# Bidirectional delta-rule and Fourier mixer block with gated feed-forward

A Trainium2 kernel in Tile, and a series of changes to it. Each change is traced through the code, then its result is given.

The kernel projects the input with float32r high and low parts, runs twelve head pairs of a bidirectional chunked delta-rule recurrence plus a Fourier branch, and then applies the output projection, normalisation, a gated feed-forward stage and a second normalisation. For each pair, `prepare` builds the decays with two masked scans. `invert` then solves thirty-two unit-triangular 32x32 systems on Pool, redistributing data over partitions through the DRAM tiles `md` and `td`, and `recur` walks four chunks in both directions. Every call is recorded in `Program`, which derives `preds` from overlapping tile regions, estimates start times and issues the calls in order of those times. The framework adds the semaphore waits for the dependencies it tracks, and each `Ring` reuses a fixed set of SBUF or PSUM tiles.

## The inputs

The reference program's inputs, by name, type and shape:

~~~text
x: float32 [1, 256, 2048]
w_in: float32 [1, 2048, 5600]
mu_shift: float32 [1, 5088]
w_up_f: float32 [1, 64, 1536]
w_up_b: float32 [1, 64, 1536]
w0_f: float32 [1, 1536]
w0_b: float32 [1, 1536]
a_up_f: float32 [1, 64, 1536]
a_up_b: float32 [1, 64, 1536]
a0_f: float32 [1, 1536]
a0_b: float32 [1, 1536]
g_up: float32 [1, 224, 1536]
k_k: float32 [1, 1536]
k_a: float32 [1, 1536]
r_k: float32 [1, 24, 64]
lnx_g: float32 [1, 1536]
lnx_b: float32 [1, 1536]
w_out: float32 [1, 2048, 2048]
ln1_g: float32 [1, 2048]
ln1_b: float32 [1, 2048]
w_ffn_gate: float32 [1, 2048, 5632]
w_ffn_up: float32 [1, 2048, 5632]
w_ffn_down: float32 [1, 5632, 2048]
ln2_g: float32 [1, 2048]
ln2_b: float32 [1, 2048]
~~~

## The kernel

This version passes the check below.

~~~python
import heapq
import math
from contextlib import ExitStack, contextmanager
import numpy as np
import concourse.bass as bass
import concourse.tile as tile
from concourse import mybir
F32 = mybir.dt.float32
F32R = mybir.dt.float32r
AF = mybir.ActivationFunctionType
OP = mybir.AluOpType
PSUM = bass.MemoryType.PSUM
D = 2048
S = 256
KD = D // 128
FW = 512
RW = 1536
NPAIR = RW // 128
DFF = 5632
FT = DFF // 128
ALPHA = 2.0 ** 0.25
LN_EPS = 1e-5
GN_EPS = 64e-5
C1 = -0.5 * math.exp(-0.5)
T_W, T_A, T_G0, T_G1 = 0, 1, 2, 3
T_F = 4
T_R = 8
T_K = 20
T_V = 32
NT = 44
V_MU = 0
V_W0F = 44
V_W0B = V_W0F + 12
V_A0F = V_W0B + 12
V_A0B = V_A0F + 12
V_KK = V_A0B + 12
V_KA = V_KK + 12
V_RK = V_KA + 12
V_LG = V_RK + 12
V_LB = V_LG + 12
V_G1 = V_LB + 12
V_B1 = V_G1 + 16
NV = V_B1 + 16
def view(t, off, dims, parts=None):
    base = t if parts is None else t[parts[0]:parts[1]]
    return bass.AP(tensor=base.tensor, offset=base.offset + off, ap=[list(base.ap[0])] + [list(d) for d in dims])
class Queue:
    def __init__(self, prog, name, engine):
        self.prog, self.name, self.engine = prog, name, engine
    def __getattr__(self, method):
        return lambda *a, **k: self.prog.add(self, method, a, k)
class Program:
    def __init__(self, nc):
        self.nc = nc
        self.ops, self.tiles, self.bias = [], {}, 0
        self.act, self.dve, self.pool = Queue(self, "act", nc.scalar), Queue(self, "dve", nc.vector), Queue(self, "pool", nc.gpsimd)
        self.pe, self.sp = Queue(self, "pe", nc.tensor), Queue(self, "sp", nc.sync)
    @contextmanager
    def ahead(self, n):
        self.bias, old = n, self.bias
        yield
        self.bias = old
    @staticmethod
    def region(ap):
        dims, t = [list(d) for d in ap.ap], ap.tensor
        if str(t._space) == "MemoryType.PSUM" or bass.MemoryType.PSUM in str(t._space):
            step = dims[0][0]
            p0 = ap.offset // step
            return sum(1 << q for q in range(p0 // 32, (p0 + dims[0][1] - 1) // 32 + 1)), 1
        if "SB" not in str(t._space):
            return 1, 1
        width = 1
        for n in t.shape[1:]:
            width *= n
        p0, f0 = divmod(ap.offset, width)
        quads = sum(1 << q for q in range(p0 // 32, (p0 + dims[0][1] - 1) // 32 + 1))
        free = sorted(([abs(s), n, s] for s, n in dims[1:] if n > 1 and s), key=lambda d: d[0])
        f0 += sum(s * (n - 1) for _, n, s in free if s < 0)
        mask = 1
        for s, n, _ in free:
            if s == 1 and mask == 1:
                mask = (1 << n) - 1
                continue
            m = 0
            for j in range(n):
                m |= mask << (j * s)
            mask = m
        return quads, mask << f0
    @staticmethod
    def count(ap):
        n = 1
        for _, k in list(ap.ap)[1:]:
            n *= k
        return n
    def cost(self, eng, method, outs, ins, k, args):
        n = max(self.count(x) for x in outs + ins)
        psum = any(bass.MemoryType.PSUM in str(x.tensor._space) for x in outs + ins if hasattr(x.tensor, "_space"))
        ptrs = sum(1 for x in ins if self.count(x) == 1) if n > 1 else 0
        if eng == "pe":
            n, m = self.count(outs[0]), self.count(ins[0])
            if ins[0].dtype == F32R:
                return max(107, n / 2.4 + 3)
            if method == "transpose":
                return 109 if m == 128 and ins[0].ap[0][1] == 128 else 56
            return max(m, n) * 4 / 2.4 * (1.0 if max(m, n) > 64 else 0.76) if m != 32 else 30
        if eng == "act":
            return 50 + 0.833 * n + 93 * ptrs + (40 if not psum else 0)
        if eng == "pool":
            return (40 if method == "memset" else 130) + (0.9 if method == "memset" else 2.15) * n + 150 * ptrs
        if eng == "sp":
            return max(500, 4 * self.count(outs[0]) * list(outs[0].ap)[0][1] / 360)
        if method == "reciprocal":
            return 65 + 6.5 * n
        half = method in ("tensor_copy", "tensor_scalar") and not psum
        return 65 + (0.52 if half else 1.04) * n + 60 * ptrs
    def add(self, queue, method, args, kw):
        aps = [x for x in list(args) + list(kw.values()) if hasattr(x, "tensor") and hasattr(x, "ap")]
        outs = [kw["out"]] if "out" in kw else aps[:1]
        ins = [x for x in aps if x is not outs[0]]
        eng = queue.name
        op = len(self.ops)
        preds = {}
        for x, write in [(x, False) for x in ins] + [(x, True) for x in outs]:
            t = x.tensor
            if not hasattr(t, "_space"):
                continue
            quads, mask = self.region(x)
            log = self.tiles.setdefault(t.name, [])
            keep = []
            for o, q, m, w in log:
                if (w or write) and q & quads and m & mask:
                    preds[o] = max(preds.get(o, 0), 1)
                    if write and not q & ~quads and not m & ~mask:
                        continue
                keep.append((o, q, m, w))
            keep.append((op, quads, mask, write))
            self.tiles[t.name] = keep
        preds.pop(op, None)
        table = None
        if method == "activation":
            f = args[2] if len(args) > 2 else kw.get("func")
            table = {AF.Sqrt: "sqrt", AF.Silu: "silu", AF.Exp: "exp", AF.Tanh: "exp"}.get(f)
        self.ops.append(dict(q=queue, method=method, args=args, kw=kw, preds=list(preds), cost=self.cost(eng, method, outs, ins, kw, args),
                             prio=op - self.bias, table=table))
    LAT = {"act": (143, 131, 159, 270, 124), "dve": (128, 127, 155, 256, 120), "pool": (75, 74, 102, 250, 67),
           "pe": (197, 200, 200, 0, 190), "sp": (1900, 1900, 1900, 2000, 1900)}
    def flush(self):
        ops = self.ops
        succs, missing, ready = [[] for _ in ops], [0] * len(ops), [0.0] * len(ops)
        for n, o in enumerate(ops):
            missing[n] = len(o["preds"])
            for p in o["preds"]:
                succs[p].append(n)
        names = ["act", "dve", "pool", "pe", "sp"]
        free = dict.fromkeys(names, 0.0)
        waiting, able = {e: [] for e in names}, {e: [] for e in names}
        start, table = [0.0] * len(ops), None
        for n, o in enumerate(ops):
            if not missing[n]:
                heapq.heappush(waiting[o["q"].name], (0.0, n))
        left, busy = len(ops), dict.fromkeys(names, 0.0)
        while left:
            best = None
            for e in names:
                w, a = waiting[e], able[e]
                while w and w[0][0] <= free[e]:
                    r, n = heapq.heappop(w)
                    heapq.heappush(a, (ops[n]["prio"], n))
                t = free[e] if a else (w[0][0] if w else None)
                if t is not None and (best is None or t < best[0]):
                    best = (t, e)
            t, e = best
            if not able[e]:
                free[e] = t
                continue
            _, n = heapq.heappop(able[e])
            o = ops[n]
            c = o["cost"]
            if e == "act" and o["table"] not in (None, table):
                c, table = c + 1300, o["table"]
            start[n], free[e] = t, t + c
            busy[e] += c
            left -= 1
            for s in succs[n]:
                ready[s] = max(ready[s], t + c + self.LAT[e][names.index(ops[s]["q"].name)])
                missing[s] -= 1
                if not missing[s]:
                    heapq.heappush(waiting[ops[s]["q"].name], (ready[s], s))
        self.length, self.busy, self.start = max(free.values()), busy, start
        for n in sorted(range(len(ops)), key=lambda n: (start[n], n)):
            o = ops[n]
            getattr(o["q"].engine, o["method"])(*o["args"], **o["kw"])
        self.ops, self.tiles = [], {}
class Ring:
    def __init__(self, pool, name, shape, n, dt=F32):
        self.tiles, self.at = [pool.tile(shape, dt, name=f"{name}{j}", tag=f"{name}{j}", bufs=1) for j in range(n)], 0
    def next(self):
        self.at += 1
        return self.tiles[(self.at - 1) % len(self.tiles)]
HEAD = ((0, 64), (64, 128))
INCL = (0, [[261, 2], [65, 4], [1, 64]])
EXCL = (1, [[259, 2], [65, 4], [1, 64]])
AHEAD = 10 ** 6
def body(ctx, tc, i, out, report=None):
    nc = tc.nc
    pr = Program(nc)
    act, dve, pool, pe, sp = pr.act, pr.dve, pr.pool, pr.pe, pr.sp
    ctx.enter_context(tc.manual_schedule())
    consts = ctx.enter_context(tc.tile_pool(name="consts", bufs=1))
    psum = ctx.enter_context(tc.tile_pool(name="psum", bufs=1, space=PSUM))
    dram = ctx.enter_context(tc.tile_pool(name="dram", bufs=1, space=bass.MemoryType.DRAM))
    mixer = ExitStack()
    raws = Ring(consts, "raw", [128, 1024], 3)
    his = Ring(consts, "hi", [128, 1024], 3, F32R)
    los = Ring(consts, "lo", [128, 1024], 3, F32R)
    mm, sc, ch = (Ring(psum, n, [128, 512], k) for n, k in (("mm", 2), ("sc", 2), ("ch", 3)))
    ybank = Ring(psum, "yb", [128, 512], 1)
    def weights(src):
        raw, hi, lo = raws.next(), his.next(), los.next()
        sp.dma_start(out=raw, in_=src)
        with pr.ahead(AHEAD):
            act.copy(hi, raw)
            dve.tensor_tensor(lo, raw, hi.bitcast(F32), op=OP.subtract)
        return hi, lo
    def const(name, shape):
        t = consts.tile(shape, F32, name=name)
        sp.dma_start(out=t, in_=i[name])
        return t
    vec = const("vec", [128, NV])
    ident = const("ident", [128, 128])
    ones2 = const("ones2", [128, 128])
    smask = const("smask", [128, 2, 128])
    rmask = const("rmask", [128, 260])
    eye4 = const("eye4", [128, 8, 32])
    hmu = consts.tile([128, 44], F32, name="hmu")
    omm = consts.tile([128, 44], F32, name="omm")
    dve.tensor_scalar(hmu, vec[:, V_MU:V_MU + 44], 0.5, None, op0=OP.mult)
    dve.tensor_scalar(omm, vec[:, V_MU:V_MU + 44], -1.0, 1.0, op0=OP.mult, op1=OP.add)
    hw0 = consts.tile([128, 48], F32, name="hw0")
    dve.tensor_scalar(hw0, vec[:, V_W0F:V_W0F + 48], 0.5, None, op0=OP.mult)
    hka = consts.tile([128, 12], F32, name="hka")
    omka = consts.tile([128, 12], F32, name="omka")
    dve.tensor_scalar(hka, vec[:, V_KA:V_KA + 12], 0.5, None, op0=OP.mult)
    dve.tensor_scalar(omka, vec[:, V_KA:V_KA + 12], -0.5, 1.0, op0=OP.mult, op1=OP.add)
    eps = consts.tile([128, 2], F32, name="eps")
    dve.memset(eps[:, 0:1], LN_EPS)
    dve.memset(eps[:, 1:2], GN_EPS)
    def col(base, j):
        return vec[:, base + j:base + j + 1]
    ws = Ring(consts, "w", [128, 2, 2, 4, 128], 2)
    mx = mixer.enter_context(tc.tile_pool(name="mx", bufs=1))
    mix = mx.tile([128, KD, S], F32, name="mix")
    xT = mx.tile([128, KD, 2 * S], F32R, name="xT")
    for q in range(4):
        raw = raws.next()
        sp.dma_start(out=raw, in_=i["xT"][q])
        v = raw.rearrange("p (k s) -> p k s", s=S)
        hi, lo = xT[:, 4 * q:4 * q + 4, 0:S], xT[:, 4 * q:4 * q + 4, S:2 * S]
        act.copy(hi, v)
        dve.tensor_tensor(lo, v, hi.bitcast(F32), op=OP.subtract)
    def project(wsrc, tl, src):
        acc = mm.next()
        for h in range(2):
            hi, lo = weights(wsrc[tl, h])
            for k in range(8):
                kk = h * 8 + k
                pe.matmul(acc, hi[:, k * 128:(k + 1) * 128], src[:, kk, :], start=kk == 0, stop=False)
                pe.matmul(acc[:, S:2 * S], lo[:, k * 128:(k + 1) * 128], src[:, kk, 0:S], start=False, stop=kk == 15)
        return acc
    def ring(name, shape, n):
        return Ring(mx, name, shape, n)
    evs, pms, pps = ring("ev", [128, S], 2), ring("pm", [128, S], 2), ring("pp", [128, S + 2], 2)
    pss = ring("ps", [128, S], 1)
    for t in pps.tiles:
        pool.memset(t[:, 0:S + 2:S + 1], 0.0)
    def evac(acc, dst):
        t = evs.next()
        act.copy(t, acc[:, S:2 * S])
        dve.tensor_tensor(dst, acc[:, 0:S], t, op=OP.add)
    def shifted(tl, dst):
        acc = project(i["w_in"], tl, xT)
        p, s, m = pps.next(), pss.next(), pms.next()
        evac(acc, p[:, 1:S + 1])
        dve.tensor_tensor(s, p[:, 0:S], p[:, 2:S + 2], op=OP.add)
        act.activation(m, p[:, 1:S + 1], AF.Copy, scale=omm[:, tl:tl + 1])
        dve.scalar_tensor_tensor(dst, s, hmu[:, tl:tl + 1], m, op0=OP.mult, op1=OP.add)
    lora = mx.tile([128, 4, S], F32, name="lora")
    for j, tl in enumerate((T_W, T_A, T_G0, T_G1)):
        shifted(tl, lora[:, j, :])
        if tl == T_W:
            act.activation(lora[:, j, :], lora[:, j, :], AF.Tanh)
        if tl >= T_G0:
            act.activation(lora[:, j, :], lora[:, j, :], AF.Tanh, scale=0.5)
            dve.tensor_scalar(lora[:, j, :], lora[:, j, :], 0.5, 0.5, op0=OP.mult, op1=OP.add)
    R = {n: ring(n, shape, k) for n, shape, k in (
        ("up", [128, 4, 128], 1), ("k", [128, S], 1), ("th", [128, 2, S], 1), ("ta", [128, 2, S], 1),
        ("e", [128, 2, 4, 65], 1), ("f", [128, 2, 4, 65], 1), ("dec", [128, 4, 2], 3), ("kd", [128, 2, S], 1),
        ("kx", [128, S], 1), ("sq", [128, S], 1), ("kk", [128, S], 1), ("hk", [128, S], 1), ("r", [128, S], 1),
        ("bs", [128, S], 1), ("xb", [128, 2, 4, 3, 64], 1), ("ar", [128, 2, 4, 3, 64], 2), ("bg", [128, 2 * S], 2),
        ("bk", [128, 2, 8, 64], 2), ("v", [128, S], 2), ("sv", [128, 4, 2, 2, 64], 2), ("wt", [128, 8, 64], 1),
        ("mt", [128, 32, 32], 1), ("tt", [128, 8, 32], 1), ("tmp", [128, 128], 1), ("tb", [128, 8, 32], 1),
        ("ti", [128, 8, 64], 2), ("t1", [128, 4, 32], 1), ("v1s", [128, 8, 32], 1), ("gs", [128, 128], 2),
        ("sd", [128, 2, 64], 2), ("bst", [128, 4, 6], 1), ("mv", [128, 4, 2], 1), ("rs", [128, 4], 1),
        ("yn", [128, 4, 64], 1), ("ym", [128, S], 1), ("bo", [128, S], 1))}
    md = [dram.tile([32, 32, 32], F32, name=f"md{j}") for j in range(2)]
    td = [dram.tile([32, 8, 4, 32], F32, name=f"td{j}") for j in range(2)]
    for t in R["ar"].tiles:
        pool.memset(t[64:128, :, :, 1, :], 0.0)
        pool.memset(t[0:64, :, :, 2, :], 0.0)
    for t in R["ti"].tiles:
        pool.memset(t, 0.0)
    def both(t):
        return t.rearrange("p (c t) -> p c t", t=64)[:, None].to_broadcast([128, 2, 4, 64])
    def split(t):
        return t.rearrange("p d (c t) -> p d c t", t=64)
    def prepare(p):
        up, k = R["up"].next(), R["k"].next()
        sp.dma_start(out=up, in_=i["lora_up"][p])
        shifted(T_K + p, k)
        th, ta = R["th"].next(), R["ta"].next()
        for d, (r0, r1) in enumerate(HEAD):
            z = sc.next()
            pe.matmul(z[:, 0:S], up[r0:r1, 0, :], lora[r0:r1, 0, :], start=True, stop=True)
            pe.matmul(z[:, S:2 * S], up[r0:r1, 1, :], lora[r0:r1, 1, :], start=True, stop=True)
            act.activation(th[:, d, :], z[:, 0:S], AF.Tanh, scale=0.5, bias=hw0[:, 12 * d + p:12 * d + p + 1])
            act.activation(ta[:, d, :], z[:, S:2 * S], AF.Tanh, scale=0.5, bias=hw0[:, 24 + 12 * d + p:25 + 12 * d + p])
        e, f, dec = R["e"].next(), R["f"].next(), R["dec"].next()
        ef, ff = e.rearrange("p d c t -> p d (c t)"), f.rearrange("p d c t -> p d (c t)")
        for j in range(2):
            pool.memset(view(e, 260 * j + 64 * (1 - j), [[65, 4]]), 0.0)
        dve.tensor_scalar(view(e, *INCL), split(th), C1, C1, op0=OP.mult, op1=OP.add)
        dve.tensor_tensor_scan(ff[:, 0, ::-1], rmask, ef[:, 0, ::-1], 0.0, op0=OP.mult, op1=OP.add)
        dve.tensor_tensor_scan(ff[:, 1, :], rmask, ef[:, 1, :], 0.0, op0=OP.mult, op1=OP.add)
        act.activation(e, f, AF.Exp)
        act.activation(f, f, AF.Exp, scale=-1.0)
        pool.tensor_copy(dec[:, :, 0], e[:, 0, :, 0])
        pool.tensor_copy(dec[:, :, 1], e[:, 1, ::-1, 64])
        kd, kx, sq, kk, hk = (R[n].next() for n in ("kd", "kx", "sq", "kk", "hk"))
        dve.tensor_scalar(kd, ta, hka[:, p:p + 1], omka[:, p:p + 1], op0=OP.mult, op1=OP.add)
        pool.tensor_tensor(kd, kd, k[:, None, :].to_broadcast([128, 2, S]), op=OP.mult)
        act.activation(kx, k, AF.Copy, scale=col(V_KK, p))
        act.activation(sq, kx, AF.Square)
        n2 = sc.next()
        pe.matmul(n2[:, 0:S], ones2, sq, start=True, stop=True)
        act.activation(sq, n2[:, 0:S], AF.Sqrt)
        dve.tensor_scalar(sq, sq, 1e-12, None, op0=OP.max)
        dve.reciprocal(sq, sq)
        dve.tensor_tensor(kk, kx, sq, op=OP.mult)
        dve.scalar_tensor_tensor(hk, kx, -0.5, sq, op0=OP.mult, op1=OP.mult)
        ar, xb = R["ar"].next(), R["xb"].next()
        dve.tensor_tensor(ar[:, :, :, 0, :], both(kk), view(f, *INCL), op=OP.mult)
        dve.scalar_tensor_tensor(ta, ta, 1.0, hk[:, None, :].to_broadcast([128, 2, S]), op0=OP.add, op1=OP.mult)
        dve.tensor_tensor(xb[:, :, :, 0, :], split(ta), view(e, *EXCL), op=OP.mult)
        pool.tensor_tensor(xb[:, :, :, 1, :], split(kd), view(e, *EXCL), op=OP.mult)
        act.copy(xb[64:128, :, :, 2, :], xb[64:128, :, :, 0, :])
        r, bs, bg = R["r"].next(), R["bs"].next(), R["bg"].next()
        shifted(T_R + p, r)
        for h, (a0, a1) in enumerate(HEAD):
            rb = r[a0:a1].rearrange("p (c t) -> p c t", t=64)[:, None].to_broadcast([64, 2, 4, 64])
            dve.tensor_tensor(ar[a0:a1, :, :, 1 + h, :], rb, view(f, *EXCL, parts=(a0, a1)), op=OP.mult)
        pool.tensor_tensor(bs, kd[:, 0, :], kd[:, 1, :], op=OP.add)
        dve.scalar_tensor_tensor(bs, bs, col(V_RK, p), r, op0=OP.mult, op1=OP.mult)
        bp = sc.next()
        pe.matmul(bp[:, 0:S], ones2, bs, start=True, stop=True)
        pe.matmul(bp[:, S:2 * S], up[0:112, 2, :], lora[0:112, 2, :], start=True, stop=False)
        pe.matmul(bp[:, S:2 * S], up[0:112, 3, :], lora[0:112, 3, :], start=False, stop=True)
        act.copy(bg, bp)
        w = ws.next()
        for d in (1, 0):
            for h, (a0, a1) in enumerate(HEAD):
                s = sc.next()
                for c in range(4):
                    xv = xb[a0:a1, d, c, h:h + 2, :].rearrange("p a b -> p (a b)")
                    av = ar[a0:a1, d, c, 0:2 + h:1 + h, :]
                    pe.matmul(s[:, c * 128:(c + 1) * 128], xv, av, start=True, stop=True)
                dve.tensor_tensor(w[:, d, h, :, :], s.rearrange("p (c t) -> p c t", t=128),
                                  smask[:, d:d + 1, :].to_broadcast([128, 4, 128]), op=OP.mult)
        return dict(dec=dec, ar=ar, bg=bg, w=w, xb=xb)
    def tokens(st):
        bk, xb = R["bk"].next(), st["xb"]
        for h, (a0, a1) in enumerate(HEAD):
            tp = sc.next()
            for d in range(2):
                for c in range(4):
                    q = d * 4 + c
                    xv = xb[a0:a1, d, c, h:h + 2, :].rearrange("p a b -> p (a b)")
                    pe.transpose(tp[:, q * 64:(q + 1) * 64], xv, ident[a0:a1, a0:a1])
            act.copy(bk[:, h, :, :].rearrange("p q c -> p (q c)"), tp)
        st["bk"] = bk
    def values(p, st):
        v, sv = R["v"].next(), R["sv"].next()
        shifted(T_V + p, v)
        vp = ch.next()
        for c in range(4):
            for h, (a0, a1) in enumerate(HEAD):
                b0, b1 = HEAD[1 - h]
                pe.matmul(vp[b0:b1, c * 64:(c + 1) * 64], v[a0:a1, c * 64:(c + 1) * 64], ident[a0:a1, a0:a1], start=True, stop=True)
        for h in range(2):
            b0, b1 = HEAD[1 - h]
            src = vp[b0:b1, 0:S].rearrange("p (c i) -> p c i", i=64)[:, :, None, :].to_broadcast([64, 4, 2, 64])
            act.copy(sv[b0:b1, :, :, h, :], src)
        st.update(v=v, sv=sv)
    def invert(p, st):
        w, ar = st["w"], st["ar"]
        wt, mt, tt, tmp, tb, ti, t1, v1s = (R[n].next() for n in ("wt", "mt", "tt", "tmp", "tb", "ti", "t1", "v1s"))
        mdp, tdp = md[p % 2], td[p % 2]
        for h, (a0, a1) in enumerate(HEAD):
            dve.transpose(wt[a0:a1, 4:8], w[a0:a1, 1, h, :, 0:64])
            act.copy(wt[a0:a1, 0:4], w[a0:a1, 0, h, :, 0:64])
        with pr.ahead(AHEAD):
            for h in range(2):
                for b in range(2):
                    a0, q = 64 * h + 32 * b, 16 * b + 8 * h
                    sp.dma_start(out=mdp[q:q + 8].rearrange("q s t -> s q t"), in_=wt[a0:a0 + 32, :, 32 * b:32 * b + 32])
            sp.dma_start(out=mt.rearrange("p s t -> p (s t)"), in_=mdp.rearrange("q s t -> q (s t)")[None].to_broadcast([4, 32, 1024]))
        act.copy(tt, eye4)
        for s in range(31):
            m, t = s // 4 + 1, 31 - s
            x = tmp[:, 0:m * t].rearrange("p (j t) -> p j t", t=t)
            pool.tensor_tensor(x, mt[:, s:s + 1, s + 1:32].to_broadcast([128, m, t]),
                               tt[:, 0:m, s:s + 1].to_broadcast([128, m, t]), op=OP.mult)
            pool.tensor_tensor(tt[:, 0:m, s + 1:32], tt[:, 0:m, s + 1:32], x, op=OP.add)
        with pr.ahead(AHEAD):
            for g in range(4):
                sp.dma_start(out=tdp[:, :, g, :], in_=tt[32 * g:32 * g + 32])
            for h in range(2):
                for b in range(2):
                    a0, q = 64 * h + 32 * b, 16 * b + 8 * h
                    sp.dma_start(out=tb[a0:a0 + 32], in_=tdp[q:q + 8].rearrange("q m g t -> (m g) q t"))
        v1, xo = ch.next(), ch.next()
        jobs = [(h, d) + ((64 * h, 64 * h + 32, 32, t1, 0) if d == 0 else (64 * h + 32, 64 * h, 0, tb, 4))
                for h in range(2) for d in range(2)]
        for h in range(2):
            p0, p1 = 64 * h, 64 * h + 32
            dve.transpose(t1[p0:p0 + 32], tb[p0:p0 + 32, 0:4, :])
            act.copy(ti[p0:p0 + 32, 0:4, 0:32], tb[p0:p0 + 32, 0:4, :])
            act.copy(ti[p1:p1 + 32, 0:4, 32:64], tb[p1:p1 + 32, 0:4, :])
            dve.transpose(ti[p0:p0 + 32, 4:8, 0:32], tb[p0:p0 + 32, 4:8, :])
            dve.transpose(ti[p1:p1 + 32, 4:8, 32:64], tb[p1:p1 + 32, 4:8, :])
        for h, d, s, t, cs, inv, q0 in jobs:
            for c in range(4):
                pe.matmul(v1[t:t + 32, c * 32:(c + 1) * 32], w[s:s + 32, d, h, c, cs:cs + 32], inv[s:s + 32, q0 + c, :],
                          start=True, stop=True)
        for h, d, s, t, cs, inv, q0 in jobs:
            (act.copy if d == 0 else dve.tensor_copy)(v1s[t:t + 32, 0:4].rearrange("p c j -> p (c j)"), v1[t:t + 32, 0:128])
        for h, d, s, t, cs, inv, q0 in jobs:
            for c in range(4):
                pe.matmul(xo[s:s + 32, c * 32:(c + 1) * 32], v1s[t:t + 32, c, :], ti[t:t + 32, d * 4 + c, cs:cs + 32],
                          start=True, stop=True)
        for h, d, s, t, cs, inv, q0 in jobs:
            (act.copy if d == 0 else dve.tensor_copy)(ti[s:s + 32, 4 * d:4 * d + 4, cs:cs + 32],
                                                      xo[s:s + 32, 0:128].rearrange("p (c t) -> p c t", t=32))
        for h, (a0, a1) in enumerate(HEAD):
            act.copy(w[a0:a1, :, h, :, 0:64], ar[a0:a1, :, :, 0, :])
        st["ti"] = ti
    def recur(p, st):
        w, ar, bk, sv, ti, dec = (st[n] for n in ("w", "ar", "bk", "sv", "ti", "dec"))
        y = ybank.next()
        for c in range(4):
            cd = (c, 3 - c)
            first = c == 0
            g, gs = ch.next(), R["gs"].next()
            for d in range(2):
                for h, (a0, a1) in enumerate(HEAD):
                    lo, hi = HEAD[1 - h] if first else (0, 128)
                    pe.matmul(g[a0:a1, d * 64:d * 64 + 64], w[lo:hi, d, h, cd[d], 0:64], sv[lo:hi, cd[d], d, h, :],
                              start=True, stop=True)
            act.copy(gs, g[:, 0:128])
            if not first:
                for h in range(2):
                    for d in range(2):
                        o0, cb = 64 * (cd[d] % 2), (cd[d] // 2) * 128 + h * 64
                        pe.matmul(y[o0:o0 + 64, cb:cb + 64], ar[:, d, cd[d], 1 + h, :], sv[:, cd[d], d, h, :],
                                  start=False, stop=False)
            if c in (1, 2):
                sd = R["sd"].next()
                for h, (a0, a1) in enumerate(HEAD):
                    for d in range(2):
                        act.activation(sd[a0:a1, d, :], sv[a0:a1, cd[d], d, h, :], AF.Copy, scale=dec[a0:a1, c + 1, d:d + 1])
            u = ch.next()
            for d in range(2):
                for h, (a0, a1) in enumerate(HEAD):
                    pe.matmul(u[a0:a1, d * 64:d * 64 + 64], ti[a0:a1, d * 4 + cd[d], :], gs[a0:a1, d * 64:d * 64 + 64],
                              start=True, stop=True)
            for h, (a0, a1) in enumerate(HEAD):
                dst = view(sv, cd[0] * 256 + h * 64, [[(cd[1] - cd[0]) * 256 + 128, 2], [1, 64]], parts=(a0, a1))
                (act.copy if h == 0 else dve.tensor_copy)(dst, u[a0:a1, 0:128].rearrange("p (d i) -> p d i", i=64))
            if c < 3:
                s = ch.next()
                for d in range(2):
                    for h, (a0, a1) in enumerate(HEAD):
                        pe.matmul(s[a0:a1, d * 64:d * 64 + 64], bk[:, h, d * 4 + cd[d], :], sv[:, cd[d], d, h, :],
                                  start=True, stop=True)
                for d in range(2):
                    for h, (a0, a1) in enumerate(HEAD):
                        dst, ps, dc = sv[a0:a1, cd[d] + 1 - 2 * d, d, h, :], s[a0:a1, d * 64:d * 64 + 64], dec[a0:a1, c + 1, d:d + 1]
                        if first:
                            dve.tensor_scalar(dst, ps, dc, None, op0=OP.mult)
                        else:
                            dve.scalar_tensor_tensor(dst, ps, dc, sd[a0:a1, d, :], op0=OP.mult, op1=OP.add)
            for h in range(2):
                for d in range(2):
                    o0, cb = 64 * (cd[d] % 2), (cd[d] // 2) * 128 + h * 64
                    pe.matmul(y[o0:o0 + 64, cb:cb + 64], w[:, d, h, cd[d], 64:128], sv[:, cd[d], d, h, :],
                              start=first and h == 0, stop=c == 3 and h == 1)
        bst, mv, rs, yn, ym, bo = (R[n].next() for n in ("bst", "mv", "rs", "yn", "ym", "bo"))
        yv = y[:, 0:256].rearrange("p (s n) -> p s n", n=64)
        for j in range(4):
            dve.bn_stats(bst[:, j, :], yv[:, j, :])
        for j in range(4):
            dve.bn_aggr(mv[:, j, :], bst[:, j, :])
        act.activation(rs, mv[:, :, 1], AF.Sqrt, bias=eps[:, 1:2])
        dve.reciprocal(rs, rs)
        for j in range(4):
            dve.tensor_scalar(yn[:, j, :], yv[:, j, :], mv[:, j, 0:1], rs[:, j:j + 1], op0=OP.subtract, op1=OP.mult)
        yt = ch.next()
        for j in range(2):
            pe.transpose(yt[:, j * 128:(j + 1) * 128], yn[:, 2 * j:2 * j + 2, :].rearrange("p a b -> p (a b)"), ident)
        act.activation(ym, yt[:, 0:S], AF.Identity, scale=col(V_LG, p), bias=col(V_LB, p))
        bg, v = st["bg"], st["v"]
        pool.tensor_tensor(bo, bg[:, 0:S], v, op=OP.mult)
        pool.tensor_tensor(ym, ym, bo, op=OP.add)
        pool.tensor_tensor(mix[:, 4 + p, :], ym, bg[:, S:2 * S], op=OP.mult)
    def fourier():
        ctab = R["xb"].next().rearrange("p a b c d -> p (a b c d)")[:, 0:1024].rearrange("p (a b s) -> p a b s", a=2, b=2)
        dtab = R["k"].next()
        uc = R["ta"].next().rearrange("p a (b c) -> p a b c", b=2)
        sp.dma_start(out=ctab, in_=i["dft_s"])
        sp.dma_start(out=dtab, in_=i["dft_d"])
        for g in range(4):
            acc, u = project(i["w_in"], T_F + g, xT), pps.next()[:, 1:S + 1]
            evac(acc, u)
            a, f = sc.next(), sc.next()
            for t in range(2):
                pe.matmul(a[:, t * S:(t + 1) * S], u[:, t * 128:(t + 1) * 128], dtab, start=True, stop=True)
            act.copy(uc.rearrange("p a b c -> p (a b c)"), a)
            for n in range(4):
                pe.matmul(f[:, 0:S], uc[:, n // 2, n % 2, :], ctab[:, n // 2, n % 2, :], start=n == 0, stop=n == 3)
            act.copy(mix[:, g, :], f[:, 0:S])
    for p in range(NPAIR):
        st = prepare(p)
        invert(p, st)
        tokens(st)
        values(p, st)
        recur(p, st)
    fourier()
    zs = [ws.tiles[t].rearrange("p a b c d -> p (a b c d)") for t in range(2)]
    for t in range(2):
        sp.dma_start(out=zs[t], in_=i["x"][t * 128:(t + 1) * 128, :])
    def tokens_out(wsrc, lhs, ks, banks):
        for half in range(2):
            acc = banks[half]
            for n, k in enumerate(ks):
                hi, lo = weights(wsrc[half, k])
                lh, ll = lhs(k)
                for t in range(2):
                    ts = slice(t * 128, (t + 1) * 128)
                    for a, b in ((lh, hi), (lh, lo), (ll, hi)):
                        for j in range(2):
                            pe.matmul(acc[2 * t + j], a[:, ts], b[:, j * 512:(j + 1) * 512],
                                      start=n == 0 and a is lh and b is hi, stop=n == len(ks) - 1 and a is ll)
            for t in range(2):
                for j in range(2):
                    z = zs[t][:, half * 1024 + j * 512:half * 1024 + (j + 1) * 512]
                    dve.scalar_tensor_tensor(z, z, ALPHA, acc[2 * t + j], op0=OP.mult, op1=OP.add)
    mh = Ring(mx, "mh", [128, 2, S], 3, F32R)
    def mixed(k):
        m = mh.next()
        act.copy(m[:, 0, :], mix[:, k, :])
        dve.tensor_tensor(m[:, 1, :], mix[:, k, :], m[:, 0, :].bitcast(F32), op=OP.subtract)
        return m[:, 0, :], m[:, 1, :]
    four = [mm.tiles[0], mm.tiles[1], sc.tiles[0], sc.tiles[1]]
    rest = [ch.tiles[0], ch.tiles[1], ch.tiles[2], ybank.tiles[0]]
    tokens_out(i["w_out"], mixed, list(range(KD)), [four, rest])
    pr.flush()
    if report is not None:
        report.append((pr.length, pr.busy))
    mixer.close()
    ffn = ctx.enter_context(tc.tile_pool(name="ffn", bufs=1))
    hT = ffn.tile([128, KD, 2 * S], F32R, name="hT")
    h1 = ffn.tile([128, FT, 2, S], F32R, name="h1")
    lst, lmv, lrs, hfs = (Ring(ffn, n, [128] + s, k) for n, s, k in (("lst", [4, 6], 2), ("lmv", [2], 2), ("lrs", [1], 2), ("hf", [S], 2)))
    def normalise(t):
        bst, mv, rs, z = lst.next(), lmv.next(), lrs.next(), zs[t]
        for j in range(4):
            dve.bn_stats(bst[:, j, :], z[:, j * 512:(j + 1) * 512])
        dve.bn_aggr(mv, bst)
        act.activation(rs, mv[:, 1:2], AF.Sqrt, bias=eps[:, 0:1])
        dve.reciprocal(rs, rs)
        for j in range(4):
            zj = z[:, j * 512:(j + 1) * 512]
            dve.tensor_scalar(zj, zj, mv[:, 0:1], rs, op0=OP.subtract, op1=OP.mult)
    for t in range(2):
        normalise(t)
    for k in range(KD):
        tp, hf = sc.next(), hfs.next()
        for t in range(2):
            pe.transpose(tp[:, t * 128:(t + 1) * 128], zs[t][:, k * 128:(k + 1) * 128], ident)
        act.activation(hf, tp[:, 0:S], AF.Identity, scale=col(V_G1, k), bias=col(V_B1, k))
        act.copy(hT[:, k, 0:S], hf)
        dve.tensor_tensor(hT[:, k, S:2 * S], hf, hT[:, k, 0:S].bitcast(F32), op=OP.subtract)
    gts = Ring(ffn, "gt", [128, 2, 1024], 1)
    def affine(g, b):
        for j in range(2):
            cs = slice(j * 1024, (j + 1) * 1024)
            gt = gts.next()
            sp.dma_start(out=gt[:, 0, :], in_=i[g][None, cs].to_broadcast([128, 1024]))
            sp.dma_start(out=gt[:, 1, :], in_=i[b][None, cs].to_broadcast([128, 1024]))
            for t in range(2):
                dve.tensor_tensor(zs[t][:, cs], zs[t][:, cs], gt[:, 0, :], op=OP.mult)
                dve.tensor_tensor(zs[t][:, cs], zs[t][:, cs], gt[:, 1, :], op=OP.add)
    fes = [Ring(ffn, f"fe{j}", [128, S], 2) for j in range(2)]
    for f in range(FT):
        if f == 2:
            affine("ln1_g", "ln1_b")
        parts = []
        for j in range(2):
            acc, e = project(i["w_gu"], 2 * f + j, hT), fes[j].next()
            act.copy(e, acc[:, S:2 * S])
            dve.tensor_tensor(e, acc[:, 0:S], e, op=OP.add)
            parts.append(e)
        act.activation(parts[0], parts[0], AF.Silu)
        pool.tensor_tensor(parts[0], parts[0], parts[1], op=OP.mult)
        act.copy(h1[:, f, 0, :], parts[0])
        pool.tensor_tensor(h1[:, f, 1, :], parts[0], h1[:, f, 0, :].bitcast(F32), op=OP.subtract)
    tokens_out(i["w_down"], lambda k: (h1[:, k, 0, :], h1[:, k, 1, :]), list(range(FT)), [rest, four])
    for t in range(2):
        normalise(t)
    affine("ln2_g", "ln2_b")
    for t in range(2):
        sp.dma_start(out=out[t * 128:(t + 1) * 128, :], in_=zs[t])
    pr.flush()
    if report is not None:
        report.append((pr.length, pr.busy))
def _constants():
    p = np.arange(128)
    s, t = p[:, None] % 64, np.arange(64)[None, :]
    smask = np.stack([np.concatenate([s < t, s <= t], 1), np.concatenate([s > t, s >= t], 1)], 1)
    rmask = np.ones((128, 4, 65))
    rmask[:, :, 0] = 0
    n = np.arange(S)
    ang = 2 * np.pi * ((n[:, None] * n[None, :]) % S) / S
    seq = np.stack([np.cos(ang), -np.sin(ang)], 0) / np.sqrt(S)
    seq = seq.reshape(2, 2, 128, S).transpose(2, 1, 0, 3)
    m = np.arange(128)
    ang = 2 * np.pi * ((m[:, None] * m[None, :]) % 128) / 128
    dim = np.concatenate([np.cos(ang), np.sin(ang)], 1) / np.sqrt(128)
    j = 4 * np.arange(8)[None, :, None] + p[:, None, None] // 32
    eye4 = j == np.arange(32)[None, None, :]
    return {
        "eye4": eye4, "ident": np.eye(128), "ones2": (p[:, None] // 64 == p[None, :] // 64), "smask": smask,
        "rmask": rmask.reshape(128, 260), "dft_s": seq, "dft_d": dim,
    }
def _layout(a):
    f = {k: np.ascontiguousarray(v.astype(np.float32)) for k, v in _constants().items()}
    a = {k: np.asarray(v) for k, v in a.items()}
    x = a["x"][0]
    f["x"] = x
    f["xT"] = x.T.reshape(4, 4, 128, S).transpose(0, 2, 1, 3).reshape(4, 128, 1024)
    w = a["w_in"][0]
    o_r, o_k, o_v = FW, FW + RW, FW + 2 * RW
    o_g = FW + 3 * RW
    starts = [(o_g + 224, 128), (o_g + 352, 128), (o_g, 112), (o_g + 112, 112)]
    starts += [(128 * j, 128) for j in range(4)]
    for o in (o_r, o_k, o_v):
        starts += [(o + 128 * j, 128) for j in range(NPAIR)]
    tiles = np.zeros((NT, 2, 128, 8, 128), np.float32)
    for j, (o, n) in enumerate(starts):
        tiles[j, :, :, :, :n] = w[:, o:o + n].reshape(2, 8, 128, n).transpose(0, 2, 1, 3)
    f["w_in"] = tiles.reshape(NT, 2, 128, 1024)
    vec = np.zeros((128, NV), np.float32)
    mu = a["mu_shift"][0]
    for j, (o, n) in enumerate(starts):
        if o >= FW:
            vec[:n, V_MU + j] = mu[o - FW:o - FW + n]
    for base, name in ((V_W0F, "w0_f"), (V_W0B, "w0_b"), (V_A0F, "a0_f"), (V_A0B, "a0_b"), (V_KK, "k_k"), (V_KA, "k_a"),
                       (V_RK, "r_k"), (V_LG, "lnx_g"), (V_LB, "lnx_b")):
        vec[:, base:base + 12] = a[name][0].reshape(12, 128).T
    for base, name in ((V_G1, "ln1_g"), (V_B1, "ln1_b")):
        vec[:, base:base + 16] = a[name][0].reshape(16, 128).T
    f["vec"] = vec
    up = np.zeros((NPAIR, 128, 4, 128), np.float32)
    for j, name in enumerate(("w_up", "a_up")):
        both = np.concatenate([a[name + "_f"][0], a[name + "_b"][0]], 0)
        up[:, :, j, :] = both.reshape(128, NPAIR, 128).transpose(1, 0, 2)
    up[:, :112, 2:, :] = a["g_up"][0].reshape(2, 112, NPAIR, 128).transpose(2, 1, 0, 3)
    f["lora_up"] = up
    f["w_out"] = a["w_out"][0].reshape(KD, 128, 2, 1024).transpose(2, 0, 1, 3)
    gu = np.stack([a["w_ffn_gate"][0], a["w_ffn_up"][0]], 0).reshape(2, 2, 8, 128, FT, 128)
    f["w_gu"] = gu.transpose(4, 0, 1, 3, 2, 5).reshape(2 * FT, 2, 128, 1024)
    f["w_down"] = a["w_ffn_down"][0].reshape(FT, 128, 2, 1024).transpose(2, 0, 1, 3)
    for n in ("ln1_g", "ln1_b", "ln2_g", "ln2_b"):
        f[n] = a[n][0]
    return {k: np.ascontiguousarray(v) for k, v in f.items()}
def kernel(**inputs):
    import concourse.bacc as bacc
    from concourse.bass_utils import run_bass_kernel_spmd
    host = _layout(inputs)
    nc = bacc.Bacc("TRN2", target_bir_lowering=False, num_devices=1)
    ins = {n: nc.dram_tensor(f"in_{n}_dram", v.shape, F32, kind="ExternalInput").ap() for n, v in host.items()}
    out = nc.dram_tensor("out_0_dram", (S, D), F32, kind="ExternalOutput").ap()
    with tile.TileContext(nc) as tc, ExitStack() as ctx:
        body(ctx, tc, ins, out)
    r = run_bass_kernel_spmd(nc, [{f"in_{n}_dram": v for n, v in host.items()}], core_ids=[0])
    return r.results[0]["out_0_dram"].reshape(1, S, D)
~~~

## The check

Each version is built for the chip and then run in the instruction-level simulator with its race detector on. The run must end, and the outputs must be finite and agree with the reference within bounds. A version can fail by a data race (a PSUM bank conflict among them), a semaphore race, a deadlock, NaN or inf, wrong values, a read of memory that it has not written, or a refusal by the build. The simulator fills memory that was never written with NaN and refuses most reads of bytes that still belong to an earlier tile. Tile gives a tile its slot at its first write; tiles of one tag take their slots in the order in which the code first writes them, while other ready work may be reordered; a deadlock over slots is found when the kernel is built.

## Change 1, to the kernel above

~~~diff
--- before.py
+++ after.py
@@ -645,7 +645,7 @@
     m = np.arange(128)
     ang = 2 * np.pi * ((m[:, None] * m[None, :]) % 128) / 128
     dim = np.concatenate([np.cos(ang), np.sin(ang)], 1) / np.sqrt(128)
-    j = 4 * np.arange(8)[None, :, None] + p[:, None, None] // 32
+    j = 4 * np.arange(8)[None, :, None] + p[:, None, None] % 64 // 16
     eye4 = j == np.arange(32)[None, None, :]
     return {
         "eye4": eye4, "ident": np.eye(128), "ones2": (p[:, None] // 64 == p[None, :] // 64), "smask": smask,
~~~

The change gives row index `j` in the `eye4` table a partition term of `p % 64 // 16` in place of `p // 32`, and leaves `invert` as it was. Two things are to be checked: whether the row group `eye4` gives each partition of `tt` is the `g` under which `tdp` stores it, and whether the bound `m = s // 4 + 1` still covers every nonzero row.

`mt` is loaded from `mdp.rearrange("q s t -> q (s t)")[None].to_broadcast([4, 32, 1024])`, so partition p = 32*g + q holds matrix q. The store `sp.dma_start(out=tdp[:, :, g, :], in_=tt[32 * g:32 * g + 32])` files that partition under the same q and under g = p // 32. Over the eight blocks of 16 partitions this g runs 0, 0, 1, 1, 2, 2, 3, 3. The new `eye4` term runs 0, 1, 2, 3, 0, 1, 2, 3. They agree on partitions 0-15 and 112-127 only.

The term stays within 0 to 3, so entry m of `tt` is row 4*m plus that term. An upper-triangular row is nonzero in column s only if its index is at most s, which needs m at most s // 4. The bound `m = s // 4 + 1` covers every such row.

The storage is what breaks. Matrices 0-15 get groups 0, 2, 0, 2 in slots 0-3, and matrices 16-31 get 1, 3, 1, 3. `tb` reads `(m g)` as row 4*m + g, so row 1 of matrix 0 is really row 2, whose column 1 is zero instead of the unit diagonal. `ti` is built from `tb`, so `recur` applies false inverses in every pair and the output values are wrong.

Verdict: it gives wrong values.

Result: the version gave wrong values.

~~~text
output 0 (1, 256, 2048): relative error 3.914e-01 (under 2e-2 is asked for); farthest at (0, 6, 479): 13.91838550567627 for -2.6587209701538086
~~~

## Change 2, to the kernel above

~~~diff
--- before.py
+++ after.py
@@ -106,7 +106,7 @@
         if eng == "act":
             return 50 + 0.833 * n + 93 * ptrs + (40 if not psum else 0)
         if eng == "pool":
-            return (40 if method == "memset" else 130) + (0.9 if method == "memset" else 2.15) * n + 150 * ptrs
+            return (60 if method == "memset" else 100) + (0.9 if method == "memset" else 2.3) * n + 150 * ptrs
         if eng == "sp":
             return max(500, 4 * self.count(outs[0]) * list(outs[0].ap)[0][1] / 360)
         if method == "reciprocal":
@@ -142,8 +142,8 @@
             table = {AF.Sqrt: "sqrt", AF.Silu: "silu", AF.Exp: "exp", AF.Tanh: "exp"}.get(f)
         self.ops.append(dict(q=queue, method=method, args=args, kw=kw, preds=list(preds), cost=self.cost(eng, method, outs, ins, kw, args),
                              prio=op - self.bias, table=table))
-    LAT = {"act": (143, 131, 159, 270, 124), "dve": (128, 127, 155, 256, 120), "pool": (75, 74, 102, 250, 67),
-           "pe": (197, 200, 200, 0, 190), "sp": (1900, 1900, 1900, 2000, 1900)}
+    LAT = {"pe": 200, "act": 100, "dve": 100, "pool": 100, "sp": 2000}
+    SAME = {"pe": 0, "act": 100, "dve": 120, "pool": 100, "sp": 2000}
     def flush(self):
         ops = self.ops
         succs, missing, ready = [[] for _ in ops], [0] * len(ops), [0.0] * len(ops)
@@ -151,7 +151,7 @@
             missing[n] = len(o["preds"])
             for p in o["preds"]:
                 succs[p].append(n)
-        names = ["act", "dve", "pool", "pe", "sp"]
+        names = ["pe", "act", "dve", "pool", "sp"]
         free = dict.fromkeys(names, 0.0)
         waiting, able = {e: [] for e in names}, {e: [] for e in names}
         start, table = [0.0] * len(ops), None
@@ -182,7 +182,8 @@
             busy[e] += c
             left -= 1
             for s in succs[n]:
-                ready[s] = max(ready[s], t + c + self.LAT[e][names.index(ops[s]["q"].name)])
+                lat = self.SAME[e] if ops[s]["q"].name == e else self.LAT[e]
+                ready[s] = max(ready[s], t + c + lat)
                 missing[s] -= 1
                 if not missing[s]:
                     heapq.heappush(waiting[ops[s]["q"].name], (ready[s], s))
@@ -217,8 +218,8 @@
     ybank = Ring(psum, "yb", [128, 512], 1)
     def weights(src):
         raw, hi, lo = raws.next(), his.next(), los.next()
-        sp.dma_start(out=raw, in_=src)
         with pr.ahead(AHEAD):
+            sp.dma_start(out=raw, in_=src)
             act.copy(hi, raw)
             dve.tensor_tensor(lo, raw, hi.bitcast(F32), op=OP.subtract)
         return hi, lo
@@ -302,7 +303,7 @@
         ("ti", [128, 8, 64], 2), ("t1", [128, 4, 32], 1), ("v1s", [128, 8, 32], 1), ("gs", [128, 128], 2),
         ("sd", [128, 2, 64], 2), ("bst", [128, 4, 6], 1), ("mv", [128, 4, 2], 1), ("rs", [128, 4], 1),
         ("yn", [128, 4, 64], 1), ("ym", [128, S], 1), ("bo", [128, S], 1))}
-    md = [dram.tile([32, 32, 32], F32, name=f"md{j}") for j in range(2)]
+    md = [dram.tile([2, 16, 32, 32], F32, name=f"md{j}") for j in range(2)]
     td = [dram.tile([32, 8, 4, 32], F32, name=f"td{j}") for j in range(2)]
     for t in R["ar"].tiles:
         pool.memset(t[64:128, :, :, 1, :], 0.0)
@@ -407,12 +408,13 @@
         for h, (a0, a1) in enumerate(HEAD):
             dve.transpose(wt[a0:a1, 4:8], w[a0:a1, 1, h, :, 0:64])
             act.copy(wt[a0:a1, 0:4], w[a0:a1, 0, h, :, 0:64])
-        with pr.ahead(AHEAD):
-            for h in range(2):
-                for b in range(2):
-                    a0, q = 64 * h + 32 * b, 16 * b + 8 * h
-                    sp.dma_start(out=mdp[q:q + 8].rearrange("q s t -> s q t"), in_=wt[a0:a0 + 32, :, 32 * b:32 * b + 32])
-            sp.dma_start(out=mt.rearrange("p s t -> p (s t)"), in_=mdp.rearrange("q s t -> q (s t)")[None].to_broadcast([4, 32, 1024]))
+        for h in range(2):
+            for b in range(2):
+                a0 = 64 * h + 32 * b
+                sp.dma_start(out=mdp[b, 8 * h:8 * h + 8].rearrange("q s t -> s q t"), in_=wt[a0:a0 + 32, :, 32 * b:32 * b + 32])
+        for b in range(2):
+            sp.dma_start(out=mt[64 * b:64 * b + 64].rearrange("p s t -> p (s t)"),
+                         in_=mdp[b].rearrange("q s t -> q (s t)")[None].to_broadcast([4, 16, 1024]))
         act.copy(tt, eye4)
         for s in range(31):
             m, t = s // 4 + 1, 31 - s
@@ -420,13 +422,13 @@
             pool.tensor_tensor(x, mt[:, s:s + 1, s + 1:32].to_broadcast([128, m, t]),
                                tt[:, 0:m, s:s + 1].to_broadcast([128, m, t]), op=OP.mult)
             pool.tensor_tensor(tt[:, 0:m, s + 1:32], tt[:, 0:m, s + 1:32], x, op=OP.add)
-        with pr.ahead(AHEAD):
+        for b in range(2):
             for g in range(4):
-                sp.dma_start(out=tdp[:, :, g, :], in_=tt[32 * g:32 * g + 32])
-            for h in range(2):
-                for b in range(2):
-                    a0, q = 64 * h + 32 * b, 16 * b + 8 * h
-                    sp.dma_start(out=tb[a0:a0 + 32], in_=tdp[q:q + 8].rearrange("q m g t -> (m g) q t"))
+                sp.dma_start(out=tdp[16 * b:16 * b + 16, :, g, :], in_=tt[64 * b + 16 * g:64 * b + 16 * g + 16])
+        for h in range(2):
+            for b in range(2):
+                a0, q = 64 * h + 32 * b, 16 * b + 8 * h
+                sp.dma_start(out=tb[a0:a0 + 32], in_=tdp[q:q + 8].rearrange("q m g t -> (m g) q t"))
         v1, xo = ch.next(), ch.next()
         jobs = [(h, d) + ((64 * h, 64 * h + 32, 32, t1, 0) if d == 0 else (64 * h + 32, 64 * h, 0, tb, 4))
                 for h in range(2) for d in range(2)]
@@ -645,7 +647,7 @@
     m = np.arange(128)
     ang = 2 * np.pi * ((m[:, None] * m[None, :]) % 128) / 128
     dim = np.concatenate([np.cos(ang), np.sin(ang)], 1) / np.sqrt(128)
-    j = 4 * np.arange(8)[None, :, None] + p[:, None, None] // 32
+    j = 4 * np.arange(8)[None, :, None] + p[:, None, None] % 64 // 16
     eye4 = j == np.arange(32)[None, None, :]
     return {
         "eye4": eye4, "ident": np.eye(128), "ones2": (p[:, None] // 64 == p[None, :] // 64), "smask": smask,
~~~

The change regroups the partitions of `mt`, `tt` and `eye4` into two halves of four 16-partition groups, reshapes `md`, and revises the cost model, latencies and DMA priorities. Two things are to be checked: whether `mt`, `eye4` and the `tdp` writes assign each partition the same matrix and row group, and whether the recorded `preds` order every reuse of `raw`, `md` and `td` under the new priorities.

The write `mdp[b, 8 * h:8 * h + 8]` puts eight matrices at r = 8*h onward in half b. `mt[64 * b:64 * b + 64]` receives that half broadcast as `[4, 16, 1024]`, so partition p = 64*b + 16*g + r holds matrix r of half b. There `p[:, None, None] % 64 // 16` is g. The store `tt[64 * b + 16 * g:64 * b + 16 * g + 16]` goes to `tdp[16 * b:16 * b + 16, :, g, :]`: matrix 16*b + r, group g. The `tb` loads start at `q = 16 * b + 8 * h`, the same numbering. All 128 partitions agree.

For DRAM, `region` returns `1, 1`, so every access to one `md` or `td` tile overlaps every other. Writes chain, loads follow the last write, and the pair two later writes only after those loads. A `raw` tile comes round after three uses, and its DMA has the earlier `act.copy` and `dve.tensor_tensor` reads as predecessors.

Priority only chooses among calls whose `missing` count is zero. A successor starts at least one positive cost after its predecessor, so issue order respects `preds`, and every wait points to a call issued earlier.

Verdict: it passes the check.

Result: the version passed the check.

## Change 3, on top of change 2

~~~diff
--- before.py
+++ after.py
@@ -310,6 +310,8 @@
         pool.memset(t[0:64, :, :, 2, :], 0.0)
     for t in R["ti"].tiles:
         pool.memset(t, 0.0)
+    for j in range(2):
+        pool.memset(view(R["e"].tiles[0], 260 * j + 64 * (1 - j), [[65, 4]]), 0.0)
     def both(t):
         return t.rearrange("p (c t) -> p c t", t=64)[:, None].to_broadcast([128, 2, 4, 64])
     def split(t):
@@ -647,7 +649,7 @@
     m = np.arange(128)
     ang = 2 * np.pi * ((m[:, None] * m[None, :]) % 128) / 128
     dim = np.concatenate([np.cos(ang), np.sin(ang)], 1) / np.sqrt(128)
-    j = 4 * np.arange(8)[None, :, None] + p[:, None, None] % 64 // 16
+    j = 4 * np.arange(8)[None, :, None] + p[:, None, None] // 32
     eye4 = j == np.arange(32)[None, None, :]
     return {
         "eye4": eye4, "ident": np.eye(128), "ones2": (p[:, None] // 64 == p[None, :] // 64), "smask": smask,
~~~

The change adds a setup memset of the gap columns of `R["e"].tiles[0]`, keeps the memset in `prepare`, and sets the partition term of `eye4` to `p // 32`. Two things are to be checked: whether the gap columns of `e` are zero at each pair's scans, and whether the row group in `eye4` matches the `g` under which the `tdp` writes store each partition of `tt`.

In `prepare` the two `pool.memset(view(e, 260 * j + 64 * (1 - j), [[65, 4]]), 0.0)` calls still stand before the scans. They write columns 64, 129, 194, 259 and 260, 325, 390, 455. `act.activation(e, f, AF.Exp)` of the previous pair overwrites all 520 columns, but the memset that follows in program order has that write among its `preds`, and the scans have the memset among theirs. The gaps are zero for every pair; the setup memset only writes the same zeros once earlier.

`mt` holds matrix r of half b on partition p = 64*b + 16*g + r, and the store files that partition as `tdp[16 * b:16 * b + 16, :, g, :]`. Over the eight blocks of 16 partitions, g is 0, 1, 2, 3, 0, 1, 2, 3. The term `p // 32` gives 0, 0, 1, 1, 2, 2, 3, 3, which agrees only on partitions 0-15 and 112-127.

Slots 0-3 of matrices 0-15 therefore hold groups 0, 0, 1, 1, and those of matrices 16-31 hold 2, 2, 3, 3. `tb` takes slot (m, g) as row 4*m + g, so row 1 of matrix 0 is a copy of row 0. The inverses in `ti` are false for every pair, and the output values are wrong.

Verdict: it gives wrong values.

Result: the version gave wrong values.

~~~text
output 0 (1, 256, 2048): relative error 4.211e-01 (under 2e-2 is asked for); farthest at (0, 219, 100): -4.718085289001465 for 13.197650909423828
~~~

## Change 4, on top of change 2

~~~diff
--- before.py
+++ after.py
@@ -310,6 +310,8 @@
         pool.memset(t[0:64, :, :, 2, :], 0.0)
     for t in R["ti"].tiles:
         pool.memset(t, 0.0)
+    for j in range(2):
+        pool.memset(view(R["e"].tiles[0], 260 * j + 64 * (1 - j), [[65, 4]]), 0.0)
     def both(t):
         return t.rearrange("p (c t) -> p c t", t=64)[:, None].to_broadcast([128, 2, 4, 64])
     def split(t):
@@ -327,8 +329,6 @@
             act.activation(ta[:, d, :], z[:, S:2 * S], AF.Tanh, scale=0.5, bias=hw0[:, 24 + 12 * d + p:25 + 12 * d + p])
         e, f, dec = R["e"].next(), R["f"].next(), R["dec"].next()
         ef, ff = e.rearrange("p d c t -> p d (c t)"), f.rearrange("p d c t -> p d (c t)")
-        for j in range(2):
-            pool.memset(view(e, 260 * j + 64 * (1 - j), [[65, 4]]), 0.0)
         dve.tensor_scalar(view(e, *INCL), split(th), C1, C1, op0=OP.mult, op1=OP.add)
         dve.tensor_tensor_scan(ff[:, 0, ::-1], rmask, ef[:, 0, ::-1], 0.0, op0=OP.mult, op1=OP.add)
         dve.tensor_tensor_scan(ff[:, 1, :], rmask, ef[:, 1, :], 0.0, op0=OP.mult, op1=OP.add)
~~~

The change moves the memset of the gap columns of `e` out of `prepare` into the setup code, where it runs once on `R["e"].tiles[0]`. Two things are to be checked: whether those columns still hold zero when the two scans of every pair read them, and whether the setup view addresses exactly the columns that the `INCL` write of `e` leaves out.

`R["e"]` has one tile, and all twelve pairs use it. In each pair the scans read `ef` into `ff`, and then `act.activation(e, f, AF.Exp)` writes all 520 columns of `e`, gaps included. At a gap `rmask` is 0, so the scan restarts with the gap's own value there and carries it through the following 64 columns. Pair 0 starts from 0 and leaves exp(0) = 1 in the gap. Pair 1 turns 1 into 2.72, pair 2 turns that into about 15.2, and pair 3 leaves about 3.8e6.

The second place is in order. The setup view covers 64, 129, 194, 259 and 260, 325, 390, 455. `INCL` starts its blocks at 0, 65, 130, 195 and at 261, 326, 391, 456, each 64 long, and omits exactly those eight columns.

The zeros therefore serve only the first pair. In pair 4 every block of `f` starts at about 3.8e6, and its 64 increments, each between 2*`C1` and 0, subtract at most about 39. All 520 columns on all 128 partitions are far above the fp32 limit of exp, near 88, so `act.activation(e, f, AF.Exp)` yields inf throughout.

Verdict: it produces NaN or inf.

Result: the version produced NaN or inf.

~~~text
NonfiniteError: dt.float32@f0_114_set:[[520, 128], [1, 520]]_acted has 66560 nonfinite elements, 100%
~~~

## Change 5, to the kernel above

~~~diff
--- before.py
+++ after.py
@@ -420,13 +420,13 @@
             pool.tensor_tensor(x, mt[:, s:s + 1, s + 1:32].to_broadcast([128, m, t]),
                                tt[:, 0:m, s:s + 1].to_broadcast([128, m, t]), op=OP.mult)
             pool.tensor_tensor(tt[:, 0:m, s + 1:32], tt[:, 0:m, s + 1:32], x, op=OP.add)
-        with pr.ahead(AHEAD):
+        for b in range(2):
             for g in range(4):
-                sp.dma_start(out=tdp[:, :, g, :], in_=tt[32 * g:32 * g + 32])
-            for h in range(2):
-                for b in range(2):
-                    a0, q = 64 * h + 32 * b, 16 * b + 8 * h
-                    sp.dma_start(out=tb[a0:a0 + 32], in_=tdp[q:q + 8].rearrange("q m g t -> (m g) q t"))
+                sp.dma_start(out=tdp[16 * b:16 * b + 16, :, g, :], in_=tt[64 * b + 16 * g:64 * b + 16 * g + 16])
+        for h in range(2):
+            for b in range(2):
+                a0, q = 64 * h + 32 * b, 16 * b + 8 * h
+                sp.dma_start(out=tb[a0:a0 + 32], in_=tdp[q:q + 8].rearrange("q m g t -> (m g) q t"))
         v1, xo = ch.next(), ch.next()
         jobs = [(h, d) + ((64 * h, 64 * h + 32, 32, t1, 0) if d == 0 else (64 * h + 32, 64 * h, 0, tb, 4))
                 for h in range(2) for d in range(2)]
~~~

The change makes the `tdp` writes read `tt` in 16-partition groups, one half per `b`, and takes the `tdp` and `tb` DMAs out of `pr.ahead(AHEAD)`. Two things are to be checked: whether each `tt` slice holds the matrices and row group of its `tdp` destination, given `mt` and `eye4`, and whether every `tb` load still follows all the `tdp` writes.

The load of `mt` repeats all 32 matrices four times, so partition p holds matrix p % 32, and `eye4` gives it row group p // 32. The new store reads `tt[64 * b + 16 * g:64 * b + 16 * g + 16]` into `tdp[16 * b:16 * b + 16, :, g, :]`. On p = 64*b + 16*g + r the held matrix is 16*(g % 2) + r, and the held group is 2*b + g // 2. The destination wants matrix 16*b + r and group g. Both agree for b = 0, g = 0 and for b = 1, g = 3, and for none of the other six slices.

The order is intact. `region` returns `1, 1` for DRAM, so each of the eight `tdp` writes after the first has the one before it in `preds`, and each `tb` load has the last of them. Leaving `pr.ahead(AHEAD)` changes priority alone.

What the loads fetch is misplaced. For b = 0, slot g = 1 of matrix r holds group 0 of matrix 16 + r, and slot g = 2 holds group 1 of matrix r. `tb` treats slot (m, g) as row 4*m + g, so rows of different systems and wrong indices are assembled into `ti`. `recur` multiplies by these false inverses, and the output values are wrong.

Verdict: it gives wrong values.

Result: the version gave wrong values.

~~~text
output 0 (1, 256, 2048): relative error 4.327e-01 (under 2e-2 is asked for); farthest at (0, 219, 100): -4.84182071685791 for 13.197650909423828
~~~

## Change 6, on top of change 2

~~~diff
--- before.py
+++ after.py
@@ -106,7 +106,7 @@
         if eng == "act":
             return 50 + 0.833 * n + 93 * ptrs + (40 if not psum else 0)
         if eng == "pool":
-            return (60 if method == "memset" else 100) + (0.9 if method == "memset" else 2.3) * n + 150 * ptrs
+            return (40 if method == "memset" else 130) + (0.9 if method == "memset" else 2.15) * n + 150 * ptrs
         if eng == "sp":
             return max(500, 4 * self.count(outs[0]) * list(outs[0].ap)[0][1] / 360)
         if method == "reciprocal":
@@ -142,8 +142,8 @@
             table = {AF.Sqrt: "sqrt", AF.Silu: "silu", AF.Exp: "exp", AF.Tanh: "exp"}.get(f)
         self.ops.append(dict(q=queue, method=method, args=args, kw=kw, preds=list(preds), cost=self.cost(eng, method, outs, ins, kw, args),
                              prio=op - self.bias, table=table))
-    LAT = {"pe": 200, "act": 100, "dve": 100, "pool": 100, "sp": 2000}
-    SAME = {"pe": 0, "act": 100, "dve": 120, "pool": 100, "sp": 2000}
+    LAT = {"act": (143, 131, 159, 270, 124), "dve": (128, 127, 155, 256, 120), "pool": (75, 74, 102, 250, 67),
+           "pe": (197, 200, 200, 0, 190), "sp": (1900, 1900, 1900, 2000, 1900)}
     def flush(self):
         ops = self.ops
         succs, missing, ready = [[] for _ in ops], [0] * len(ops), [0.0] * len(ops)
@@ -151,7 +151,7 @@
             missing[n] = len(o["preds"])
             for p in o["preds"]:
                 succs[p].append(n)
-        names = ["pe", "act", "dve", "pool", "sp"]
+        names = ["act", "dve", "pool", "pe", "sp"]
         free = dict.fromkeys(names, 0.0)
         waiting, able = {e: [] for e in names}, {e: [] for e in names}
         start, table = [0.0] * len(ops), None
@@ -182,8 +182,7 @@
             busy[e] += c
             left -= 1
             for s in succs[n]:
-                lat = self.SAME[e] if ops[s]["q"].name == e else self.LAT[e]
-                ready[s] = max(ready[s], t + c + lat)
+                ready[s] = max(ready[s], t + c + self.LAT[e][names.index(ops[s]["q"].name)])
                 missing[s] -= 1
                 if not missing[s]:
                     heapq.heappush(waiting[ops[s]["q"].name], (ready[s], s))
~~~

The change replaces the scheduler's Pool cost, its `LAT` and `SAME` tables and its engine order with per-pair latency tuples and the order `act`, `dve`, `pool`, `pe`, `sp`. Two things are to be checked: whether the recorded `preds` alone keep every issue order correct whatever the estimated times, and whether each `LAT` tuple is indexed in the order that `names` lists.

In `add`, `preds` comes from tiles and regions only: a call that overlaps an earlier one, where either writes, records it. An old entry is dropped only when a new write covers it, and that write has just recorded it. In `flush` a call enters `waiting` only when `missing` reaches zero, and its ready time is at least t + c plus the latency. Every cost branch is positive and the smallest latency is 0, so a successor's start lies strictly after its predecessor's start. Sorting by `(start[n], n)` therefore issues producers first under any table of positive costs and non-negative latencies. Since every wait points back in this one order, the queues cannot block one another. In PSUM a region is whole quadrants with mask 1, so matmuls that set and then use a `start` in one bank keep their order too.

`names` lists `act`, `dve`, `pool`, `pe`, `sp`, and `names.index(ops[s]["q"].name)` picks the consumer's column. Each tuple has five entries. The 0 in the `pe` row stands at index 3, the `pe` column, and `sp` has 1900 at index 4. Pool's cost and the engine order move estimated times and ties, not dependencies. The matrix and row-group layout is untouched.

Verdict: it passes the check.

Result: the version passed the check.

## Change 7, to the kernel above

~~~diff
--- before.py
+++ after.py
@@ -420,13 +420,13 @@
             pool.tensor_tensor(x, mt[:, s:s + 1, s + 1:32].to_broadcast([128, m, t]),
                                tt[:, 0:m, s:s + 1].to_broadcast([128, m, t]), op=OP.mult)
             pool.tensor_tensor(tt[:, 0:m, s + 1:32], tt[:, 0:m, s + 1:32], x, op=OP.add)
-        with pr.ahead(AHEAD):
+        for b in range(2):
             for g in range(4):
-                sp.dma_start(out=tdp[:, :, g, :], in_=tt[32 * g:32 * g + 32])
-            for h in range(2):
-                for b in range(2):
-                    a0, q = 64 * h + 32 * b, 16 * b + 8 * h
-                    sp.dma_start(out=tb[a0:a0 + 32], in_=tdp[q:q + 8].rearrange("q m g t -> (m g) q t"))
+                sp.dma_start(out=tdp[16 * b:16 * b + 16, :, g, :], in_=tt[64 * b + 16 * g:64 * b + 16 * g + 16])
+        for h in range(2):
+            for b in range(2):
+                a0, q = 64 * h + 32 * b, 16 * b + 8 * h
+                sp.dma_start(out=tb[a0:a0 + 32], in_=tdp[q:q + 8].rearrange("q m g t -> (m g) q t"))
         v1, xo = ch.next(), ch.next()
         jobs = [(h, d) + ((64 * h, 64 * h + 32, 32, t1, 0) if d == 0 else (64 * h + 32, 64 * h, 0, tb, 4))
                 for h in range(2) for d in range(2)]
@@ -645,7 +645,7 @@
     m = np.arange(128)
     ang = 2 * np.pi * ((m[:, None] * m[None, :]) % 128) / 128
     dim = np.concatenate([np.cos(ang), np.sin(ang)], 1) / np.sqrt(128)
-    j = 4 * np.arange(8)[None, :, None] + p[:, None, None] // 32
+    j = 4 * np.arange(8)[None, :, None] + p[:, None, None] % 64 // 16
     eye4 = j == np.arange(32)[None, None, :]
     return {
         "eye4": eye4, "ident": np.eye(128), "ones2": (p[:, None] // 64 == p[None, :] // 64), "smask": smask,
~~~

The change makes the `tdp` writes read `tt` in 16-partition groups outside `pr.ahead(AHEAD)`, and gives `eye4` the partition term `p % 64 // 16`. Two things are to be checked: whether the matrix that the broadcast into `mt` puts on each partition is the one under which `tdp` stores that partition's `tt`, and whether the row group in `eye4` equals the `g` of that write.

`mt` is filled by `mdp.rearrange("q s t -> q (s t)")[None].to_broadcast([4, 32, 1024])`, so partition p holds matrix p % 32. The store takes p = 64*b + 16*g + r and files it as matrix 16*b + r. Since 64*b is a multiple of 32, p % 32 is 16*(g % 2) + r. The two numbers agree only when g % 2 equals b: for g = 0 and 2 in the first half, and g = 1 and 3 in the second. The other four slices, 64 of the 128 partitions, carry another matrix.

The row group holds. The `eye4` term `p % 64 // 16` is g on that partition, the same `g` that indexes `tdp[16 * b:16 * b + 16, :, g, :]`.

So each stored row has the right index and a correct unit diagonal, but half the rows come from the wrong system. For matrix r below 16, rows 1 and 3 modulo 4 belong to the inverse of matrix 16 + r; for matrix 16 + r, rows 0 and 2 modulo 4 belong to matrix r. The `tb` loads gather these mixed rows, and `t1` and `ti` are built from them. `recur` uses them in all twelve pairs, and the output values are wrong.

Verdict: it gives wrong values.

Result: the version gave wrong values.

~~~text
output 0 (1, 256, 2048): relative error 7.848e-02 (under 2e-2 is asked for); farthest at (0, 64, 1748): 5.543264865875244 for 9.772844314575195
~~~

## Change 8, on top of change 2

~~~diff
--- before.py
+++ after.py
@@ -422,13 +422,13 @@
             pool.tensor_tensor(x, mt[:, s:s + 1, s + 1:32].to_broadcast([128, m, t]),
                                tt[:, 0:m, s:s + 1].to_broadcast([128, m, t]), op=OP.mult)
             pool.tensor_tensor(tt[:, 0:m, s + 1:32], tt[:, 0:m, s + 1:32], x, op=OP.add)
-        for b in range(2):
+        with pr.ahead(AHEAD):
             for g in range(4):
-                sp.dma_start(out=tdp[16 * b:16 * b + 16, :, g, :], in_=tt[64 * b + 16 * g:64 * b + 16 * g + 16])
-        for h in range(2):
-            for b in range(2):
-                a0, q = 64 * h + 32 * b, 16 * b + 8 * h
-                sp.dma_start(out=tb[a0:a0 + 32], in_=tdp[q:q + 8].rearrange("q m g t -> (m g) q t"))
+                sp.dma_start(out=tdp[:, :, g, :], in_=tt[32 * g:32 * g + 32])
+            for h in range(2):
+                for b in range(2):
+                    a0, q = 64 * h + 32 * b, 16 * b + 8 * h
+                    sp.dma_start(out=tb[a0:a0 + 32], in_=tdp[q:q + 8].rearrange("q m g t -> (m g) q t"))
         v1, xo = ch.next(), ch.next()
         jobs = [(h, d) + ((64 * h, 64 * h + 32, 32, t1, 0) if d == 0 else (64 * h + 32, 64 * h, 0, tb, 4))
                 for h in range(2) for d in range(2)]
~~~

The change makes the `tdp` writes read `tt` in four 32-partition groups covering all 32 matrices, and puts the `tdp` and `tb` DMAs under `pr.ahead(AHEAD)`. Two things are to be checked: whether each `tt` slice holds the matrices and row group of its `tdp` destination, given `mt` and `eye4`, and whether the raised priority keeps those DMAs behind the writes they read.

`mt[64 * b:64 * b + 64]` receives `mdp[b]` broadcast as `[4, 16, 1024]`, so partition p holds matrix 16*(p // 64) + p % 16. `eye4` gives it row group p % 64 // 16. The new store `tdp[:, :, g, :]` from `tt[32 * g:32 * g + 32]` files it as matrix p % 32 with group p // 32. Partitions 0-15 are right: matrix r, group 0. Partitions 16-31 hold matrix r, group 1, and are filed as matrix 16 + r, group 0. Partitions 32-47 hold matrix r, group 2, filed as group 1. Partitions 64-79 hold matrix 16 + r, group 0, filed as matrix r, group 2. Of the eight blocks only 0-15 and 112-127 land where they belong.

The raised priority does no harm. A call becomes eligible when its `missing` count reaches zero, so the `tdp` stores follow the last Pool write of `tt`. The DRAM region `1, 1` puts each `tb` load behind the last store.

The order is right and the contents are not. `tb` reads slot (m, g) as row 4*m + g, so row 1 of matrix 0 is row 2 of that inverse. `ti` is false in every pair, and the output values are wrong.

Verdict: it gives wrong values.

Result: the version gave wrong values.

~~~text
output 0 (1, 256, 2048): relative error 4.016e-01 (under 2e-2 is asked for); farthest at (0, 195, 1959): -11.469265937805176 for 5.427420616149902
~~~
